# A change to a kernel

A Trainium2 kernel in Tile for eight cores. Each change is traced through the code before it is run; then its result is given, and at the end why.

## The inputs

From the reference program:

~~~python
D_MODEL = 1024
BATCH = 1
SEQ = 256
DEPTH = 1
D_MIX = D_MODEL
MOBA_HEADS = 8
MOBA_HEAD_DIM = 64
MOBA_WIDTH = MOBA_HEADS * MOBA_HEAD_DIM
MOBA_BLOCK = 256
MOBA_TOPK = 3
MOBA_QCHUNK = 128
ROPE_THETA = 500000.0
ROPE_DIM = MOBA_HEAD_DIM // 4
DN_HEADS = 4
DN_KEY_DIM = 128
DN_VAL_DIM = 128
DN_QK_WIDTH = DN_HEADS * DN_KEY_DIM
DN_WIDTH = DN_HEADS * DN_VAL_DIM
DN_CONV = 4
DN_CONV_CH = 2 * DN_QK_WIDTH + DN_WIDTH
DN_CHUNK = 64
IN_SPLITS = (MOBA_WIDTH, MOBA_WIDTH, MOBA_WIDTH, MOBA_WIDTH,
             DN_QK_WIDTH, DN_QK_WIDTH, DN_WIDTH, DN_WIDTH, DN_HEADS, DN_HEADS)
D_IN = sum(IN_SPLITS)
NORM_EPS = 1e-6
NEG_INF = -1e30
kernel_name = "hymba_moba_gated_deltanet_layer"
_drawn_inputs = setup_float32
def setup_float32(seed: int = 0) -> dict:
    key = jax.random.key(0)
    ks = jax.random.split(key, 12)
    f32 = jnp.float32
    nrm = lambda k_, shape: jax.random.normal(k_, shape, f32)
    x = nrm(ks[0], (BATCH, SEQ, D_MODEL))
    c = nrm(ks[1], (BATCH, D_MODEL))
    ada_w = nrm(ks[2], (DEPTH, D_MODEL, 3 * D_MODEL)) * (0.5 * D_MODEL ** -0.5)
    ada_b = 0.01 * nrm(ks[3], (DEPTH, 3 * D_MODEL))
    pre_norm_w = 1.0 + 0.02 * nrm(ks[4], (DEPTH, D_MODEL))
    post_norm_w = 1.0 + 0.02 * nrm(ks[5], (DEPTH, D_MODEL))
    w_in = nrm(ks[6], (DEPTH, D_MODEL, D_IN)) * D_MODEL ** -0.5
    conv_w = nrm(ks[7], (DEPTH, DN_CONV, DN_CONV_CH)) * DN_CONV ** -0.5
    a_log = jnp.log(jax.random.uniform(ks[8], (DEPTH, DN_HEADS), f32, 1.0, 16.0))
    dt = jnp.exp(jax.random.uniform(ks[9], (DEPTH, DN_HEADS), f32, math.log(0.001), math.log(0.1)))
    dt_bias = dt + jnp.log(-jnp.expm1(-dt))
    dn_norm_w = 1.0 + 0.02 * nrm(ks[10], (DEPTH, DN_VAL_DIM))
    w_out = nrm(ks[11], (DEPTH, D_MIX, D_MODEL)) * D_MIX ** -0.5
    return {"x": x, "c": c, "ada_w": ada_w, "ada_b": ada_b, "pre_norm_w": pre_norm_w,
            "post_norm_w": post_norm_w, "w_in": w_in, "conv_w": conv_w, "a_log": a_log,
            "dt_bias": dt_bias, "dn_norm_w": dn_norm_w, "w_out": w_out}
def setup_float32(seed=0):
    import zlib
    import numpy as np
    out = dict(_drawn_inputs(seed))
    spreads = {}
    factors = {'ada_b': 4.716, 'pre_norm_w': 6.122, 'post_norm_w': 22.603, 'dn_norm_w': 27.97}
    for name, (base, spread) in spreads.items():
        noise = np.random.default_rng([zlib.crc32(name.encode()), seed]).standard_normal(out[name].shape)
        drawn = base * np.exp(spread * noise) if base else spread * noise
        out[name] = __import__('jax').numpy.asarray(drawn.astype(out[name].dtype))
    for name, factor in factors.items():
        out[name] = (out[name] * factor).astype(out[name].dtype)
    return out
def setup_inputs():
    return {k: jnp.asarray(v).astype(jnp.bfloat16) for k, v in setup_float32(0).items()}
~~~

## The kernel

This version passes the check below. Lines that stand in the diff are not repeated here, as marked.

~~~python
import numpy as np
import ml_dtypes
import concourse.bass as bass
from concourse import mybir
BF = mybir.dt.bfloat16
F32 = mybir.dt.float32
ACT = mybir.ActivationFunctionType
OP = mybir.AluOpType
AX = mybir.AxisListType
GROUPS = [list(range(8))]
NEG = -1e30
def input_shard_spec():
    eight = ("core_a", "core_b", "hbm")
    return {"c": (None, eight), "ada_w": (None, eight, None)}
def _consts():
    i = np.arange(128)
# ... lines 17 to 27 stand in the diff
    m_caus = np.where(r >= c, 0.0, NEG)
    i16 = ((i[:, None] % 16) == np.arange(16)[None, :]).astype(np.float64)
    perm = np.zeros((128, 128))
    for base in (0, 64):
        for a in range(8):
            perm[base + a + 8, base + a] = 1.0
            perm[base + a, base + a + 8] = 1.0
    blk = ((r % 32) == (c % 32)).astype(np.float64)
    t = np.arange(256, dtype=np.float64)
    inv = np.power(500000.0, -np.arange(0, 16, 2, dtype=np.float64) / 16.0)
    ang = t[None, :] * inv[:, None]
    cos = np.ones((128, 256))
    sin = np.zeros((128, 256))
    for base in (0, 64):
        cos[base : base + 8] = np.cos(ang)
# ... lines 43 to 49 stand in the diff
def kernel(tc, ins, outs):
    nc = tc.nc
    out = outs[0]
    ci, ca, cbm = _consts()
    ci_d = nc.inline_tensor(ci, name="ci")
    ca_d = nc.inline_tensor(ca, name="ca")
    cb_d = nc.inline_tensor(cbm, name="cbm")
    PE, DVE, SC, GP = nc.tensor, nc.vector, nc.scalar, nc.gpsimd
    ld = nc.sync.dma_start
    with tc.sbuf_pool(name="sb", bufs=1) as sb, tc.psum_pool(name="ps", bufs=1) as psp, tc.manual_schedule():
        bk = [psp.tile([128, 512], F32, name=f"bank{i}") for i in range(8)]
        def st(shape, dt=BF, name=None):
            return sb.tile(list(shape), dt, name=name)
        def mm(o, l, r, a=True, z=True, **kw):
            PE.matmul(o, lhsT=l, rhs=r, start=a, stop=z, **kw)
        def coll(out_t):
            h = tc.collective(replica_groups=GROUPS, shared_outs=[out_t], sems=1)
            return h, h.__enter__()
        ada = st([128, 3072], name="ada")
        ld(out=ada[:, 0:1024], in_=ins["ada_w"][0, :, 0:1024])
        c_sb = st([128, 1], name="c_sb")
        SC.dma_start(out=c_sb[:], in_=ins["c"][0, :].rearrange("(p o) -> p o", o=1))
        ld(out=ada[:, 1024:2048], in_=ins["ada_w"][0, :, 1024:2048])
        SC.preload_act_table_set("natural_log_exp_and_others")
        x_sb = st([128, 2, 1024], name="x_sb")
        xr = ins["x"][0, :, :].rearrange("(t p) d -> p t d", p=128)
        ld(out=x_sb[:, 0, :], in_=xr[:, 0, :])
        ld(out=x_sb[:, 1, :], in_=xr[:, 1, :])
        Ic = st([128, 128], name="Ic")
        ld(out=Ic[:], in_=ci_d[:, :])
        I = Ic[:]
        pid = nc.sync.partition_id()
        par = pid % 2
        hd = pid // 2
        h128 = hd * 128
# ... lines 85 to 92 stand in the diff
        w3 = st([128, 8, 192], name="w3")
        wo = st([128, 8, 1024], name="wo")
        xg = st([128, 256], name="xg")
        mhalf = st([128, 2], F32, name="mhalf")
        GP.memset(mhalf[:], -0.5)
        phalf = st([128, 2], F32, name="phalf")
# ... lines 99 to 106 stand in the diff
        gh128 = ghd * 128
        dpar = DVE.partition_id() % 2
        rows = st([44, 128], name="rows")
        cw3 = ins["conv_w"][0, :, :].rearrange("t (g n) -> t g n", g=3)
        GP.dma_start(out=rows[0:12, :], in_=cw3[:, :, bass.ds(gh128, 128)])
        GP.dma_start(out=rows[12:36, :], in_=ins["ada_b"][0, :].rearrange("(m p) -> m p", p=128))
        GP.dma_start(out=rows[36:44, :], in_=ins["pre_norm_w"][0, :].rearrange("(m p) -> m p", p=128))
# ... lines 114 to 128 stand in the diff
        SC.activation(ec[:], c_sb[:], ACT.Exp, scale=-1.0)
        DVE.tensor_scalar(ec[:], ec[:], 1.0, None, OP.add)
        DVE.reciprocal(ec[:], ec[:])
        scb = st([128, 1], name="scb")
        DVE.tensor_tensor(scb[:], ec[:], c_sb[:], OP.mult)
        pmod = bk[4]
# ... lines 135 to 140 stand in the diff
        rsx = st([128, 2], F32, name="rsx")
        lnx = st([128, 2], F32, name="lnx")
        dgx = st([128, 2, 128], name="dgx")
        def xsq(t):
            SC.activation(junk[:], x_sb[:, t, 0:512], ACT.Square, accum_out=ssx[:, 2 * t : 2 * t + 1])
            DVE.scalar_tensor_tensor(
                junk2[:], x_sb[:, t, 512:1024], 1.0, x_sb[:, t, 512:1024], OP.mult, OP.mult,
                accum_out=ssx[:, 2 * t + 1 : 2 * t + 2],
            )
        def xadd(t):
            DVE.tensor_tensor(lnx[:, t : t + 1], ssx[:, 2 * t : 2 * t + 1], ssx[:, 2 * t + 1 : 2 * t + 2], OP.add)
        def xln(t):
            l1 = lnx[:, t : t + 1]
            SC.activation(l1, l1, ACT.Ln, scale=1.0 / 1024, bias=epsx[:])
            SC.activation(rsx[:, t : t + 1], l1, ACT.Exp, scale=-0.5)
        def xdg(t):
            DVE.tensor_scalar(dgx[:, t, :], I, rsx[:, t : t + 1], None, OP.mult)
            for c in range(8):
# ... lines 159 to 165 stand in the diff
        warm(bk[7], 5)
        inc = cc1.remote_dma_broadcast_einops(mall[:], mpart[:], remote_sem=cc1.sems[0], repeat="R p f -> S p R f")
        first = ld(out=w1[:, 0:4, 0:128], in_=wr[:, 0:4, bass.ds(h128 + 2560, 128)])
        tc.add_manual_dep(
            first.ins, hold.ins.name,
# ... lines 171 to 178 stand in the diff
        ld(out=w1[:, :, 128:256], in_=wr[:, :, bass.ds(h128 + 2048, 128)])
        ld(out=w3[:, :, 0:64], in_=wr[:, :, bass.ds(pid * 64 + 1024, 64)])
        ld(out=w3[:, :, 64:128], in_=wr[:, :, bass.ds(pid * 64 + 1536, 64)])
        ld(out=w3[:, :, 128:192], in_=wr[:, :, bass.ds(pid * 64 + 3584, 64)])
        ld(out=ada[:, 2048:3072], in_=ins["ada_w"][0, :, 2048:3072])
        wsrc = ins["w_out"][0, :, :].rearrange("(s r p) n -> s p r n", s=2, p=64)
        ld(out=wo[0:64, :, :], in_=wsrc[0])
        ld(out=wo[64:128, :, :], in_=wsrc[1])
        for g in range(4):
            ld(out=xg[32 * g : 32 * g + 32, :], in_=ins["x"][0, bass.ds(pid * 32, 32), 256 * g : 256 * g + 256])
        cc1.wait_inc(cc1.sems[0], inc, acquire=[mall[:]])
        h1.__exit__(None, None, None)
        msum = st([128, 16], F32, name="msum")
        prow = bk[4][:, 64:108]
        mm(prow, rows[:], I[0:44, 0:44])
        pc = st([128, 44], F32, name="pc")
        xadd(0)
        xsq(1)
        xln(0)
        xadd(1)
        xdg(0)
        xln(1)
        DVE.tensor_copy(pc[:], prow)
        xdg(1)
        DVE.tensor_reduce(msum[:], mall[:].rearrange("p r f -> p f r"), AX.X, OP.add)
        DVE.tensor_tensor(msum[:], msum[:], pc[:, 12:28], OP.add)
        DVE.scalar_tensor_tensor(msum[:, 8:16], msum[:, 8:16], 1.0, pc[:, 36:44], OP.add, OP.mult)
        dgw = st([128, 12, 128], name="dgw")
        for g3 in (1, 2):
            for t in range(4):
                j = 3 * t + g3
                GP.tensor_scalar(dgw[:, j, :], I, pc[:, j : j + 1], None, OP.mult)
# ... lines 211 to 226 stand in the diff
        def conv(o, j):
# ... lines 228 to 304 stand in the diff
        mm(pA[:, 128:256], k1, k1)
        mm(pA[:, 256:384], k1, k0)
        ksq = st([128, 256], name="ksq")
        DVE.tensor_tensor(ksq[:], kT, kT, OP.mult)
# ... lines 309 to 338 stand in the diff
            DVE.scalar_tensor_tensor(T[:, b, :], pAd[:, b, :], s_(b), DTIN[:, b, :], OP.mult, OP.mult)
# ... lines 340 to 420 stand in the diff
                MT[:, b, :].rearrange("p (a j) -> p a j", j=16),
                RT8[:, b, :].unsqueeze(1).to_broadcast([128, 8, 16]),
# ... lines 423 to 477 stand in the diff
        DVE.tensor_copy(gpart[:], pgt)
        inc = cc2.remote_dma_broadcast_einops(gall[:], gpart[:], remote_sem=cc2.sems[0], repeat="R p f -> S p R f")
        cc2.wait_inc(cc2.sems[0], inc, acquire=[gall[:]])
        h2.__exit__(None, None, None)
        oall = st([128, 8, 32], name="oall")
        h3, cc3 = coll(oall[:])
        cf32 = st([128, 256], F32, name="cf32")
        GP.tensor_copy(cf32[:, 0:128], I)
        GP.tensor_copy(cf32[:, 128:256], BLK)
        IF, BLKF = cf32[:, 0:128], cf32[:, 128:256]
        dnw = st([128, 64], name="dnw")
        GP.dma_start(out=dnw[:], in_=ins["dn_norm_w"][:, bass.ds(gpar * 64, 64)].to_broadcast([128, 64]))
        pnw = st([128, 256], name="pnw")
        for g in range(4):
            GP.dma_start(
# ... lines 493 to 573 stand in the diff
        fall = st([128, 8, 256], name="fall")
        h4 = tc.collective(replica_groups=GROUPS, shared_outs=[fall[:]], sems=2)
# ... lines 576 to 582 stand in the diff
                    py[32 * g4 : 32 * g4 + 32, 0:256], oall[:, r, :], wo[:, r, 256 * g4 : 256 * g4 + 256],
                    r == 0, r == 7, tile_position=(0, 32 * g4),
                )
        ysq = st([128, 1], F32, name="ysq")
        jy = st([128, 256], F32, name="jy")
        SC.activation(jy[:], py[:, 0:256], ACT.Square, accum_out=ysq[:])
        pys = bk[3]
        mm(pys[:, 0:1], BLKF, ysq[:])
        ry = st([128, 1], F32, name="ry")
        SC.activation(ry[:], pys[:, 0:1], ACT.Ln, scale=1.0 / 1024, bias=epsx[:])
        SC.activation(ry[:], ry[:], ACT.Exp, scale=-0.5)
        yg = st([128, 256], F32, name="yg")
        DVE.tensor_tensor(yg[:], py[:, 0:256], gp[:], OP.mult)
        fin = st([128, 256], name="fin")
        od = out[0, :, :].rearrange("(r t) n -> t r n", t=32)
        DVE.scalar_tensor_tensor(fin[:], yg[:], ry[:], xg[:], OP.mult, OP.add)
        incs = []
        for hf in range(2):
            s64 = slice(64 * hf, 64 * hf + 64)
            incs.append(
                cc4.remote_dma_broadcast_einops(
                    fall[s64], fin[s64, :], remote_sem=cc4.sems[hf], repeat="R p f -> S p R f"
                )
            )
        for hf in range(2):
            s64 = slice(64 * hf, 64 * hf + 64)
            cc4.wait_inc(cc4.sems[hf], incs[hf], acquire=[fall[s64]])
            for g in (2 * hf, 2 * hf + 1):
                e = nc.sync if g % 2 == 0 else SC
                e.dma_start(out=od[:, :, 256 * g : 256 * g + 256], in_=fall[32 * g : 32 * g + 32, :, :])
        h4.__exit__(None, None, None)
~~~

## The check

Each version is built for the chip and then run in the instruction-level simulator with its race detector on. The run must end, and the outputs must be finite and agree with the reference within bounds. A version can fail by a data race, a semaphore race, a deadlock, NaN or inf, wrong values, a read of memory that it has not written, or a refusal by the build. The simulator fills memory that was never written with NaN and refuses most reads of bytes that still belong to an earlier tile. Tile gives a tile its slot at its first write; tiles of one tag take their slots in the order in which the code first writes them, while other ready work may be reordered; a deadlock over slots is found when the kernel is built. The race detector takes semaphore waits and drains, with what follows from them, as order. Queue order serves between TensorE's matmuls and transposes, except in the row-tile case below; on another engine it does not order a compute instruction's write after an earlier compute instruction's read, whatever the distance. It also counts as data races, when nothing orders them, two engines on one PSUM bank and 32-partition quadrant, reads included; two matmuls from different row tiles of one tiling mode into one bank and quadrant; and two Pool instructions in which different Q7 cores both read or both write the same 16 partitions, the cores being counted from each operand's start partition. A wait on an engine's compute instruction covers its earlier compute instructions. Most reads of SBUF or PSUM bytes last written under another tensor's name are refused, padding included.

## Change 1, to the kernel above

~~~diff
--- before.py
+++ after.py
@@ -17,11 +17,8 @@
     r, c = i[:, None], i[None, :]
     ident = np.eye(128)
     upper = (r <= c).astype(np.float64)
-    ones = np.ones((128, 128))
     same = (r // 16) == (c // 16)
     bd = same.astype(np.float64)
-    m_u = np.where(r <= c, 0.0, NEG)
-    m_s = np.where(r > c, 0.0, -NEG)
     m_in = (same & (r > c)).astype(np.float64)
     m_int = (same & (r < c)).astype(np.float64)
     m_off = (~same & (r > c)).astype(np.float64)
@@ -43,7 +40,7 @@
         cos[base + 8 : base + 16] = np.cos(ang)
         sin[base : base + 8] = -np.sin(ang)
         sin[base + 8 : base + 16] = np.sin(ang)
-    a = np.concatenate([upper, upper, ones, ones, m_u, m_s, m_in, m_int, m_off, bd, i16], axis=1)
+    a = np.concatenate([upper, 1.0 - upper, -upper, m_in, m_int, m_off, bd, i16], axis=1)
     b = np.concatenate([m_caus, perm, blk, cos, sin], axis=1)
     f = lambda z: z.astype(ml_dtypes.bfloat16)
     return f(ident), f(a), f(b)
@@ -85,8 +82,7 @@
         wr = ins["w_in"][0, :, :].rearrange("(c p) n -> p c n", p=128)
         wg = st([128, 8, 5], name="wg")
         ld(out=wg[:], in_=wr[:, :, bass.ds(hd + 4096, 5)])
-        A = st([128, 1296], name="A")
-        ld(out=A[:, 0:768], in_=ca_d[:, 0:768])
+        A = st([128, 912], name="A")
         Bc = st([128, 896], name="Bc")
         w1 = st([128, 8, 384], name="w1")
         w2 = st([128, 8, 128], name="w2")
@@ -99,8 +95,13 @@
         GP.memset(phalf[:], 0.5)
         epsx = st([128, 1], F32, name="epsx")
         GP.memset(epsx[:], 1e-6)
+        one1 = st([128, 1], name="one1")
+        GP.memset(one1[:], 1.0)
+        ONE1 = one1[:]
         pad = st([128, 3, 259], name="pad")
         GP.memset(pad[:, :, 0:3], 0.0)
+        mall = st([128, 8, 16], F32, name="mall")
+        h1, cc1 = coll(mall[:])
         gpid = GP.partition_id()
         gpar = gpid % 2
         ghd = gpid // 2
@@ -114,15 +115,9 @@
         adt = st([128, 2], name="adt")
         GP.dma_start(out=adt[:, 0:1], in_=ins["a_log"][:, bass.ds(ghd, 1)].to_broadcast([128, 1]))
         GP.dma_start(out=adt[:, 1:2], in_=ins["dt_bias"][:, bass.ds(ghd, 1)].to_broadcast([128, 1]))
-        mall = st([128, 8, 16], F32, name="mall")
-        h1, cc1 = coll(mall[:])
-        UPP, UU1, UU = A[:, 128:256], A[:, 128:512], A[:, 0:256]
-        UU_1 = A[:, 0:384]
-        ONES = A[:, 256:384]
-        M_U, M_S = A[:, 512:640], A[:, 640:768]
-        M_IN, M_INT, M_OFF, BD = A[:, 768:896], A[:, 896:1024], A[:, 1024:1152], A[:, 1152:1280]
-        I16 = A[:, 1280:1296]
-        ONE1 = A[:, 256:257]
+        UPP, LOW, NUPP = A[:, 0:128], A[:, 128:256], A[:, 256:384]
+        M_IN, M_INT, M_OFF, BD = A[:, 384:512], A[:, 512:640], A[:, 640:768], A[:, 768:896]
+        I16 = A[:, 896:912]
         M_CAUS, PERM, BLK = Bc[:, 0:128], Bc[:, 128:256], Bc[:, 256:384]
         COS, SIN = Bc[:, 384:640], Bc[:, 640:896]
         ec = st([128, 1], F32, name="ec")
@@ -135,6 +130,7 @@
         for m in range(16):
             mm(pmod[:, m : m + 1], ada[:, 128 * m : 128 * m + 128], scb[:])
         mpart = st([128, 16], F32, name="mpart")
+        hold = DVE.tensor_copy(mpart[:], pmod[:, 0:16])
         ssx = st([128, 4], F32, name="ssx")
         junk = st([128, 512], F32, name="junk")
         junk2 = st([128, 512], F32, name="junk2")
@@ -159,7 +155,6 @@
                 o = 256 * (c % 2) + 128 * t
                 mm(bk[c // 2][:, o : o + 128], x_sb[:, t, 128 * c : 128 * c + 128], dgx[:, t, :])
         xsq(0)
-        hold = DVE.tensor_copy(mpart[:], pmod[:, 0:16])
         def warm(b, n):
             for _ in range(n):
                 mm(b[:], ada[:, 0:128], ada[:, 0:512])
@@ -171,8 +166,9 @@
             mybir.DependencyInfo(mybir.DependencyClass.Sync, mybir.DependencyReason.DATA), reason="order",
         )
         ld(out=w1[:, 4:8, 0:128], in_=wr[:, 4:8, bass.ds(h128 + 2560, 128)])
+        ld(out=A[:, 0:384], in_=ca_d[:, 0:384])
         ld(out=w1[:, :, 256:384], in_=wr[:, :, bass.ds(h128 + 3072, 128)])
-        ld(out=A[:, 768:1296], in_=ca_d[:, 768:1296])
+        ld(out=A[:, 384:912], in_=ca_d[:, 384:912])
         ld(out=w2[:, :, 0:64], in_=wr[:, :, bass.ds(pid * 64, 64)])
         ld(out=w2[:, :, 64:128], in_=wr[:, :, bass.ds(pid * 64 + 512, 64)])
         ld(out=Bc[:], in_=cb_d[:, :])
@@ -211,16 +207,25 @@
         hT = st([128, 8, 256], name="hT")
         pg = bk[5]
         pk, pv, pq = bk[6][:, 0:256], bk[7][:, 0:256], bk[7][:, 256:512]
-        for c in range(8):
+        nea = st([128, 1], F32, name="nea")
+        SC.activation(nea[:], adt[:, 0:1], ACT.Exp)
+        dtf = st([128, 1], F32, name="dtf")
+        GP.tensor_copy(dtf[:], adt[:, 1:2])
+        GP.tensor_scalar(nea[:], nea[:], -1.0, None, OP.mult)
+        order = [0, 2, 1, 3, 4, 6, 5, 7]
+        for n, c in enumerate(order):
             src = bk[c // 2][:, 256 * (c % 2) : 256 * (c % 2) + 256]
             sc, sh = msum[:, 8 + c : 9 + c], msum[:, c : c + 1]
-            if c % 2 == 0:
+            if n % 2 == 0:
                 DVE.tensor_scalar(hT[:, c, :], src, sc, sh, OP.mult, OP.add)
             else:
                 SC.activation(hT[:, c, :], src, ACT.Identity, scale=sc, bias=sh)
             for t in range(2):
-                mm(pg[:, 8 * t : 8 * t + 5], hT[:, c, 128 * t : 128 * t + 128], wg[:, c, :], c == 0 and t == 0, c == 7 and t == 1)
-            mm(pk, w1[:, c, 0:128], hT[:, c, :], c == 0, c == 7)
+                mm(
+                    pg[:, 8 * t : 8 * t + 5], hT[:, c, 128 * t : 128 * t + 128], wg[:, c, :],
+                    n == 0 and t == 0, n == 7 and t == 1,
+                )
+            mm(pk, w1[:, c, 0:128], hT[:, c, :], n == 0, n == 7)
         def proj_f(p, w, lo, c0=0, c1=8):
             for c in range(c0, c1):
                 mm(p, w[:, c, lo : lo + 128], hT[:, c, :], c == 0, c == 7)
@@ -228,77 +233,50 @@
             for t in range(4):
                 mm(o, dgw[:, 3 * t + [2, 1, 0][j], :], pad[:, j, t : t + 256], t == 0, t == 3)
         proj_f(pv, w1, 256)
-        SC.copy(pad[:, 1, 3:259], pk)
-        ck, cv, cq = bk[4][:, 0:256], bk[6][:, 0:256], bk[7][:, 0:256]
-        conv(ck, 1)
-        ea = st([128, 1], F32, name="ea")
-        SC.activation(ea[:], adt[:, 0:1], ACT.Exp)
-        dtf = st([128, 1], F32, name="dtf")
-        DVE.tensor_copy(dtf[:], adt[:, 1:2])
+        ck, cv, cq = bk[4][:, 0:256], bk[6][:, 0:256], bk[7][:, 256:512]
         pgv = pg[:, 0:16].rearrange("p (t f) -> p t f", t=2)
         u = st([128, 2], F32, name="u")
         DVE.tensor_scalar(u[:], pgv[:, :, 4], dtf[:], None, OP.add)
         au = st([128, 2], F32, name="au")
         DVE.scalar_tensor_tensor(au[:], u[:], -1.0, u[:], OP.mult, OP.max)
+        DVE.tensor_copy(pad[:, 1, 3:259], pk)
+        conv(ck, 1)
         beta = st([128, 2], F32, name="beta")
         SC.activation(beta[:], pgv[:, :, 0], ACT.Exp, scale=-1.0)
         SC.activation(au[:], au[:], ACT.Exp, scale=-1.0)
         SC.activation(au[:], au[:], ACT.Ln, bias=1.0)
         SC.preload_act_table_set("exp_and_others")
         g = st([128, 2], F32, name="g")
-        for t in range(4):
-            DVE.tensor_scalar(dgw[:, 3 * t, :], I, pc[:, 3 * t : 3 * t + 1], None, OP.mult)
         DVE.scalar_tensor_tensor(g[:], u[:], 0.0, au[:], OP.max, OP.add)
-        DVE.tensor_scalar(g[:], g[:], ea[:], -1.0, OP.mult, OP.mult)
         gh = st([128, 2], name="gh")
         gl = st([128, 2], name="gl")
         DVE.tensor_copy(gh[:], g[:])
         DVE.tensor_tensor(gl[:], g[:], gh[:], OP.subtract)
         DVE.tensor_copy(pad[:, 0, 3:259], pv)
+        for t in range(4):
+            DVE.tensor_scalar(dgw[:, 3 * t, :], I, pc[:, 3 * t : 3 * t + 1], None, OP.mult)
         DVE.tensor_scalar(beta[:], beta[:], 1.0, None, OP.add)
         DVE.reciprocal(beta[:], beta[:])
-        pC = bk[5][:, 16:18]
-        for i, gg in enumerate((gh, gl)):
-            mm(pC[:, 0:1], UPP, gg[:, 0:1], i == 0, i == 1)
-        for i, gg in enumerate((gh, gl)):
-            mm(pC[:, 1:2], ONES, gg[:, 0:1], i == 0, False)
-            mm(pC[:, 1:2], UPP, gg[:, 1:2], False, i == 1)
-        gc = st([128, 4], F32, name="gc")
-        DVE.tensor_copy(gc[:, 0:2], pC)
-        DVE.tensor_scalar(gc[:, 2:4], gc[:, 0:2], -1.0, None, OP.mult)
-        pG2, pG = bk[1], bk[0]
-        for i, gg in enumerate((gh, gl)):
-            mm(pG2[:, 0:384], gg[:, 0:1].to_broadcast([128, 128]), UU_1, i == 0, False)
-            mm(pG2[:, 256:384], gg[:, 1:2].to_broadcast([128, 128]), UPP, False, False)
-        mm(pG2[:, 0:128], I, M_S, False, False)
-        mm(pG2[:, 256:384], I, M_S, False, True)
-        for i, gg in enumerate((gh, gl)):
-            mm(pG[:, 0:384], gg[:, 0:1].to_broadcast([128, 128]), UU1, i == 0, False)
-            mm(pG[:, 128:384], gg[:, 1:2].to_broadcast([128, 128]), UU, False, False)
-        mm(pG[:, 0:128], I, M_U, False, False)
-        mm(pG[:, 256:384], I, M_U, False, True)
+        wide = lambda z: z.to_broadcast([128, 128])
+        pX, pY = bk[1], bk[0]
+        for b in range(2):
+            o = pX[:, 128 * b : 128 * b + 128]
+            for i, gg in enumerate((gh, gl)):
+                mm(o, wide(gg[:, b : b + 1]), UPP, i == 0, False)
+                mm(o, NUPP, wide(gg[:, b : b + 1]), False, i == 1)
         conv(cv, 0)
-        pm = bk[5][:, 256:512]
-        proj_f(pm, w2, 0)
         th = [st([128, 256], F32, name=f"th{j}") for j in range(3)]
         act = st([128, 3, 256], name="act")
         vT, kT, qT = act[:, 0, :], act[:, 1, :], act[:, 2, :]
-        def silu2(j, c):
-            SC.activation(th[j][:], c, ACT.Tanh, scale=0.5)
-            DVE.scalar_tensor_tensor(act[:, j, :], th[j][:], 1.0, c, OP.add, OP.mult)
-        silu2(1, ck)
-        DS = st([128, 3, 128], name="DS")
-        DSf = DS[:].rearrange("p a b -> p (a b)")
-        SC.activation(DSf[:, 0:128], pG2[:, 0:128], ACT.Exp, bias=gc[:, 0:1], scale=-1.0)
-        SC.activation(DSf[:, 128:384], pG2[:, 128:384], ACT.Exp, bias=gc[:, 1:2], scale=-1.0)
-        DT = st([128, 3, 128], name="DT")
-        DTf = DT[:].rearrange("p a b -> p (a b)")
-        SC.activation(DTf[:, 0:256], pG[:, 0:256], ACT.Exp, bias=gc[:, 2:3])
-        SC.activation(DTf[:, 256:384], pG[:, 256:384], ACT.Exp, bias=gc[:, 3:4])
-        bc2 = lambda m: m.unsqueeze(1).to_broadcast([128, 2, 128])
-        DIN = st([128, 2, 128], name="DIN")
-        DTIN = st([128, 2, 128], name="DTIN")
-        DOFF = st([128, 2, 128], name="DOFF")
+        aX = st([128, 256], F32, name="aX")
+        aX1 = st([128, 256], F32, name="aX1")
+        DVE.tensor_scalar(aX1[:], pX[:, 0:256], -1.0, None, OP.mult)
+        DVE.tensor_tensor(aX[:], pX[:, 0:256], aX1[:], OP.max)
+        SC.activation(th[1][:], ck, ACT.Tanh, scale=0.5)
+        E = st([128, 2, 128], name="E")
+        fl = lambda z: z.rearrange("p a b -> p (a b)")
+        SC.activation(fl(E[:]), aX[:], ACT.Exp, scale=nea[:])
+        DVE.scalar_tensor_tensor(kT, th[1][:], 1.0, ck, OP.add, OP.mult)
         pA = bk[2]
         k0, k1 = kT[:, 0:128], kT[:, 128:256]
         mm(pA[:, 0:128], k0, k0)
@@ -309,30 +287,20 @@
         pS = bk[3][:, 64:66]
         for t in range(2):
             mm(pS[:, t : t + 1], ksq[:, 128 * t : 128 * t + 128], ONE1)
-        qk = st([128, 256], name="qk")
-        SC.copy(qk[:], pm)
-        SC.activation(th[0][:], cv, ACT.Tanh, scale=0.5)
-        rt = st([128, 256], name="rt")
-        qc = st([128, 256], name="qc")
-        mq = st([64, 256], name="mq")
-        mk = st([64, 256], name="mk")
-        proj_f(pq, w1, 128)
-        prm = bk[5][:, 0:256]
-        mm(prm, PERM, qk[:])
-        ptm = bk[0][:, 0:384]
-        def proj_t(t, c0=0, c1=8):
-            for c in range(c0, c1):
-                mm(ptm[:, 192 * t : 192 * t + 192], hT[:, c, 128 * t : 128 * t + 128], w3[:, c, :], c == 0, c == 7)
-        DVE.tensor_tensor(DIN[:], DS[:, 0::2, :], bc2(M_IN), OP.mult)
+        bc2 = lambda m: m.unsqueeze(1).to_broadcast([128, 2, 128])
+        DIN = st([128, 2, 128], name="DIN")
+        DTIN = st([128, 2, 128], name="DTIN")
+        DOFF = st([128, 2, 128], name="DOFF")
+        DVE.tensor_tensor(DIN[:], E[:], bc2(M_IN), OP.mult)
+        DVE.tensor_tensor(DTIN[:], E[:], bc2(M_INT), OP.mult)
         sk = st([128, 2], F32, name="sk")
         K = st([128, 2, 128], name="K1")
         T = st([128, 2, 128], name="T1")
         pAd = pA[:, 0:256].rearrange("p (a b) -> p a b", a=2)
+        DVE.tensor_scalar(sk[:], pS, 4e-6, None, OP.add)
         DVE.tensor_tensor(K[:], pAd, DIN[:], OP.mult)
-        DVE.tensor_scalar(sk[:], pS, 4e-6, None, OP.add)
         ss = st([128, 2], F32, name="ss")
         DVE.reciprocal(ss[:], sk[:])
-        DVE.tensor_tensor(DTIN[:], DT[:, 0::2, :], bc2(M_INT), OP.mult)
         DVE.scalar_tensor_tensor(ss[:], ss[:], -1.0, beta[:], OP.mult, OP.mult)
         s_ = lambda b: ss[:, b : b + 1]
         for b in range(2):
@@ -340,81 +308,85 @@
         bs = st([128, 2], F32, name="bs")
         GP.tensor_scalar(bs[:], sk[:], 0.25, None, OP.mult)
         GP.tensor_tensor(bs[:], bs[:], phalf[:], OP.pow)
-        GP.tensor_tensor(qc[:], qk[:], COS, OP.mult)
-        DVE.tensor_tensor(rt[:], prm, SIN, OP.mult)
-        fl = lambda z: z.rearrange("p a b -> p (a b)")
-        RTp = [bk[3][:, 0:32], bk[3][:, 32:64]]
-        def tk_mm(p, T, K, wantT=True):
+        for i, gg in enumerate((gh, gl)):
+            mm(pY[:, 0:128], UPP, wide(gg[:, 1:2]), i == 0, False)
+            mm(pY[:, 0:128], wide(gg[:, 0:1]), LOW, False, i == 1)
+        for i, gg in enumerate((gh, gl)):
+            mm(pY[:, 128:256], LOW, wide(gg[:, 0:1]), i == 0, False)
+            mm(pY[:, 128:256], wide(gg[:, 1:2]), UPP, False, i == 1)
+        DX = st([128, 256], name="DX")
+        SC.activation(th[0][:], cv, ACT.Tanh, scale=0.5)
+        SC.activation(DX[:], pY[:, 0:256], ACT.Exp, scale=nea[:])
+        pm = bk[5][:, 256:512]
+        proj_f(pm, w2, 0)
+        qk = st([128, 256], name="qk")
+        SC.copy(qk[:], pm)
+        bT, bK, bR, bY = bk[1], bk[4], bk[3], bk[2]
+        def tk_mm(T, K, wantT=True):
             for b in range(2):
-                mm(p[:, 256 + 128 * b : 384 + 128 * b], T[:, b, :], K[:, b, :])
+                mm(bK[:, 128 * b : 128 * b + 128], T[:, b, :], K[:, b, :])
             if wantT:
-                for b in range(2):
-                    mm(p[:, 128 * b : 128 * b + 128], K[:, b, :], T[:, b, :])
-        def rt_mm(i, K, RT):
-            p = RTp[i % 2]
+                mm(bK[:, 256:384], K[:, 1, :], T[:, 1, :])
+                mm(bT[:, 0:128], K[:, 0, :], T[:, 0, :])
+        def tk_ev(i):
+            K = st([128, 2, 128], name=f"K{i}")
+            T = st([128, 2, 128], name=f"T{i}")
+            SC.copy(fl(K[:]), bK[:, 0:256])
+            DVE.tensor_scalar(T[:, 0, :], bT[:, 0:128], s_(0), None, OP.mult)
+            SC.activation(T[:, 1, :], bK[:, 256:384], ACT.Copy, scale=s_(1))
+            return T, K
+        def rt_mm(K, RT):
             for b in range(2):
-                mm(p[:, 16 * b : 16 * b + 16], K[:, b, :], RT(b))
-            return p
-        def rt_ev(p, RT, nm):
+                mm(bR[:, 16 * b : 16 * b + 16], K[:, b, :], RT(b))
+        def rt_ev(RT, nm):
             r = st([128, 2, 16], name=nm)
             for b in range(2):
-                DVE.scalar_tensor_tensor(r[:, b, :], p[:, 16 * b : 16 * b + 16], s_(b), RT(b), OP.mult, OP.add)
+                DVE.scalar_tensor_tensor(r[:, b, :], bR[:, 16 * b : 16 * b + 16], s_(b), RT(b), OP.mult, OP.add)
             return r
-        def tk_ev(p, i):
-            K = st([128, 2, 128], name=f"K{i}")
-            T = st([128, 2, 128], name=f"T{i}")
-            SC.copy(fl(K[:]), p[:, 256:512])
-            DVE.tensor_scalar(T[:, 0, :], p[:, 0:128], s_(0), None, OP.mult)
-            SC.activation(T[:, 1, :], p[:, 128:256], ACT.Copy, scale=s_(1))
-            return T, K
-        tk_mm(bk[4], T, K)
-        pr = rt_mm(1, K, lambda b: I16)
-        T2, K2 = tk_ev(bk[4], 2)
+        tk_mm(T, K)
+        rt_mm(K, lambda b: I16)
+        prm = bk[5][:, 0:256]
+        mm(prm, PERM, qk[:])
+        proj_f(pq, w1, 128, 0, 4)
+        T2, K2 = tk_ev(2)
+        RT1 = rt_ev(lambda b: I16, "RT1")
+        qc = st([128, 256], name="qc")
+        GP.tensor_tensor(qc[:], qk[:], COS, OP.mult)
+        DVE.tensor_tensor(DOFF[:], E[:], bc2(M_OFF), OP.mult)
+        rt = st([128, 256], name="rt")
+        DVE.tensor_tensor(rt[:], prm, SIN, OP.mult)
+        tk_mm(T2, K2)
+        rt_mm(K2, lambda b: RT1[:, b, :])
+        proj_f(pq, w1, 128, 4, 8)
+        T4, K4 = tk_ev(4)
+        RT2 = rt_ev(lambda b: RT1[:, b, :], "RT2")
         SC.copy(pad[:, 2, 3:259], pq)
-        RT1 = rt_ev(pr, lambda b: I16, "RT1")
+        KO = st([128, 2, 128], name="KO")
+        BKt = st([128, 3, 128], name="BKt")
+        mq = st([64, 256], name="mq")
+        mk = st([64, 256], name="mk")
+        DVE.scalar_tensor_tensor(vT, th[0][:], 1.0, cv, OP.add, OP.mult)
         DVE.tensor_tensor(mq[:], qc[0:64, :], rt[0:64, :], OP.add)
+        tk_mm(T4, K4, False)
+        rt_mm(K4, lambda b: RT2[:, b, :])
+        conv(cq, 2)
+        pV = bk[6][:, 0:256]
+        for t in range(2):
+            mm(pV[:, 128 * t : 128 * t + 128], vT[:, 128 * t : 128 * t + 128], I)
+        K8 = st([128, 2, 128], name="K8")
+        SC.copy(fl(K8[:]), bK[:, 0:256])
+        RT4 = rt_ev(lambda b: RT2[:, b, :], "RT4")
         DVE.tensor_tensor(mk[:], qc[64:128, :], rt[64:128, :], OP.add)
-        tk_mm(bk[1], T2, K2)
-        pr = rt_mm(2, K2, lambda b: RT1[:, b, :])
-        og = st([128, 2, 128], name="og")
-        P = st([128, 384], name="P")
-        mx = st([128, 2], F32, name="mx")
-        sm = st([128, 2], F32, name="sm")
+        DVE.tensor_tensor(KO[:], pAd, DOFF[:], OP.mult)
+        for t in range(2):
+            SC.activation(BKt[:, t, :], pV[:, 128 * t : 128 * t + 128], ACT.Copy, scale=bs[:, t : t + 1])
+        rt_mm(K8, lambda b: RT4[:, b, :])
         sp = bk[5]
         for t in range(2):
             lo, n = 128 * t, 128 * (t + 1)
             mm(sp[:, lo : lo + n], mq[:, 128 * t : 128 * t + 128], mk[:, 0:n], True, False)
             mm(sp[:, lo + n - 128 : lo + n], I, M_CAUS, False, True)
-        T4, K4 = tk_ev(bk[1], 4)
-        RT2 = rt_ev(pr, lambda b: RT1[:, b, :], "RT2")
-        KO = st([128, 2, 128], name="KO")
-        BKt = st([128, 3, 128], name="BKt")
-        DVE.tensor_tensor(DOFF[:], DS[:, 0::2, :], bc2(M_OFF), OP.mult)
-        DVE.tensor_tensor(KO[:], pAd, DOFF[:], OP.mult)
-        DVE.scalar_tensor_tensor(vT, th[0][:], 1.0, cv, OP.add, OP.mult)
-        tk_mm(bk[4], T4, K4, False)
-        pr = rt_mm(3, K4, lambda b: RT2[:, b, :])
-        pV = bk[6][:, 0:256]
-        for t in range(2):
-            mm(pV[:, 128 * t : 128 * t + 128], vT[:, 128 * t : 128 * t + 128], I)
-        conv(cq, 2)
-        K8 = st([128, 2, 128], name="K8")
-        SC.copy(fl(K8[:]), bk[4][:, 256:512])
-        RT4 = rt_ev(pr, lambda b: RT2[:, b, :], "RT4")
-        for t in range(2):
-            lo, n = 128 * t, 128 * (t + 1)
-            DVE.tensor_reduce(mx[:, t : t + 1], sp[:, lo : lo + n], AX.X, OP.max)
-        DVE.tensor_scalar(mx[:], mx[:], -0.125, None, OP.mult)
-        for t in range(2):
-            lo, n = 128 * t, 128 * (t + 1)
-            SC.activation(
-                P[:, lo : lo + n], sp[:, lo : lo + n], ACT.Exp, bias=mx[:, t : t + 1], scale=0.125,
-                accum_out=sm[:, t : t + 1],
-            )
-        DVE.tensor_tensor(BKt[:, 2, :], pA[:, 256:384], DS[:, 1, :], OP.mult)
-        pr = rt_mm(4, K8, lambda b: RT4[:, b, :])
-        proj_t(0)
-        RT8 = rt_ev(pr, lambda b: RT4[:, b, :], "RT8")
+        RT8 = rt_ev(lambda b: RT4[:, b, :], "RT8")
         MT = st([128, 2, 128], name="MT")
         for b in range(2):
             DVE.tensor_tensor(
@@ -423,55 +395,67 @@
                 BD.rearrange("p (a j) -> p a j", j=16),
                 OP.mult,
             )
-        for t in range(2):
-            SC.activation(BKt[:, t, :], pV[:, 128 * t : 128 * t + 128], ACT.Copy, scale=bs[:, t : t + 1])
-        def y_mm(p, T, Y, add):
-            for lo, n, b in ((0, 128, 0), (128, 256, 1)):
+        DVE.tensor_tensor(BKt[:, 2, :], pA[:, 256:384], DX[:, 0:128], OP.mult)
+        SC.activation(th[2][:], cq, ACT.Tanh, scale=0.5)
+        def y_mm(T, Y, add):
+            for o, lo, n, b in ((bR[:, 0:128], 0, 128, 0), (bY[:, 0:256], 128, 256, 1)):
                 if add:
-                    mm(p[:, lo : lo + n], I, Y[:, lo : lo + n], True, False)
-                mm(p[:, lo : lo + n], T[:, b, :], Y[:, lo : lo + n], not add, True)
-        def ev(i, p, py, wantK):
+                    mm(o, I, Y[:, lo : lo + n], True, False)
+                mm(o, T[:, b, :], Y[:, lo : lo + n], not add, True)
+        def n_mm(l, r):
+            for b in range(2):
+                mm(bT[:, 128 * b : 128 * b + 128], l[:, b, :], r[:, b, :])
+        def nk_mm(l, r):
+            for b in range(2):
+                mm(bK[:, 128 * b : 128 * b + 128], l[:, b, :], r[:, b, :])
+        def ev(i, wantK):
             NT = st([128, 2, 128], name=f"NT{i}")
             Y = st([128, 384], name=f"Y{i}")
             NK = None
             if wantK:
                 NK = st([128, 2, 128], name=f"NK{i}")
-                SC.copy(fl(NK[:]), p[:, 256:512])
+                SC.copy(fl(NK[:]), bK[:, 0:256])
             for b in range(2):
-                DVE.tensor_scalar(NT[:, b, :], p[:, 128 * b : 128 * b + 128], s_(b), None, OP.mult)
-            SC.copy(Y[:, 128:384], py[:, 128:384])
-            DVE.tensor_copy(Y[:, 0:128], py[:, 0:128])
+                DVE.tensor_scalar(NT[:, b, :], bT[:, 128 * b : 128 * b + 128], s_(b), None, OP.mult)
+            SC.copy(Y[:, 128:384], bY[:, 0:256])
+            DVE.tensor_copy(Y[:, 0:128], bR[:, 0:128])
             return NT, NK, Y
-        p = bk[1]
-        for b in range(2):
-            mm(p[:, 128 * b : 128 * b + 128], KO[:, b, :], MT[:, b, :])
-        for b in range(2):
-            mm(p[:, 256 + 128 * b : 384 + 128 * b], MT[:, b, :], KO[:, b, :])
-        y_mm(bk[4], MT, fl(BKt[:]), False)
+        ptm = bk[0][:, 0:384]
+        def proj_t(t):
+            for c in range(8):
+                mm(ptm[:, 192 * t : 192 * t + 192], hT[:, c, 128 * t : 128 * t + 128], w3[:, c, :], c == 0, c == 7)
+        n_mm(KO, MT)
+        nk_mm(MT, KO)
+        y_mm(MT, fl(BKt[:]), False)
+        proj_t(0)
+        NT, NK, Y = ev(1, True)
+        P = st([128, 384], name="P")
+        mx = st([128, 2], F32, name="mx")
+        sm = st([128, 2], F32, name="sm")
+        for t in range(2):
+            lo, n = 128 * t, 128 * (t + 1)
+            DVE.tensor_reduce(mx[:, t : t + 1], sp[:, lo : lo + n], AX.X, OP.max)
+        DVE.tensor_scalar(mx[:], mx[:], -0.125, None, OP.mult)
+        n_mm(NK, NT)
+        nk_mm(NT, NK)
+        y_mm(NT, Y, True)
         proj_t(1)
-        NT, NK, Y = ev(1, p, bk[4], True)
-        ptv = ptm.rearrange("p (t f) -> p t f", t=2)
-        gz = st([128, 2, 128], name="gz")
-        mvs = st([128, 2, 64], name="mvs")
-        thg = st([128, 2, 128], F32, name="thg")
-        SC.activation(th[2][:], cq, ACT.Tanh, scale=0.5)
+        NT2, NK2, Y2 = ev(2, True)
+        for t in range(2):
+            lo, n = 128 * t, 128 * (t + 1)
+            SC.activation(
+                P[:, lo : lo + n], sp[:, lo : lo + n], ACT.Exp, bias=mx[:, t : t + 1], scale=0.125,
+                accum_out=sm[:, t : t + 1],
+            )
         DVE.scalar_tensor_tensor(qT, th[2][:], 1.0, cq, OP.add, OP.mult)
-        tk_mm(bk[2], NT, NK)
-        y_mm(bk[3], NT, Y, True)
-        pPT = bk[6]
-        for j in range(3):
-            mm(pPT[:, 128 * j : 128 * j + 128], P[:, 128 * j : 128 * j + 128], I)
-        NT2, NK2, Y2 = ev(2, bk[2], bk[3], True)
-        PmT = st([128, 384], name="PmT")
-        DVE.tensor_copy(PmT[:], pPT[:, 0:384])
         qsq = st([128, 256], name="qsq")
         GP.tensor_tensor(qsq[:], qT, qT, OP.mult)
-        SC.activation(thg[:], ptv[:, :, 64:192], ACT.Tanh, scale=0.5)
-        DVE.tensor_copy(mvs[:], ptv[:, :, 0:64])
-        DVE.scalar_tensor_tensor(gz[:], thg[:], 1.0, ptv[:, :, 64:192], OP.add, OP.mult)
+        DTm = st([128, 3, 128], name="DTm")
+        GP.tensor_tensor(DTm[:, 0::2, :], E[:], bc2(UPP), OP.mult)
+        GP.tensor_copy(DTm[:, 1, :], DX[:, 128:256])
         gall = st([128, 8, 8], F32, name="gall")
         h2, cc2 = coll(gall[:])
-        pgt = bk[0][:, 400:408]
+        pgt = bk[5][:, 480:488]
         for m in range(8):
             mm(pgt[:, m : m + 1], ada[:, 2048 + 128 * m : 2048 + 128 * m + 128], scb[:])
         gpart = st([128, 8], F32, name="gpart")
@@ -493,81 +477,93 @@
                 out=pnw[32 * g : 32 * g + 32, :],
                 in_=ins["post_norm_w"][:, 256 * g : 256 * g + 256].to_broadcast([32, 256]),
             )
-        p = bk[1]
-        for b in range(2):
-            mm(p[:, 128 * b : 128 * b + 128], NK2[:, b, :], NT2[:, b, :])
-        y_mm(bk[4], NT2, Y2, True)
+        n_mm(NK2, NT2)
+        y_mm(NT2, Y2, True)
         pP = bk[7][:, 0:384]
         mm(pP[:, 0:256], k0, qT)
         mm(pP[:, 256:384], k1, qT[:, 128:256])
-        NT4, _, Y4 = ev(3, p, bk[4], False)
-        GP.tensor_scalar(dnw[:], dnw[:], -0.5, None, OP.mult)
-        GP.tensor_tensor(gz[:, :, 64:128], gz[:, :, 64:128], dnw[:].unsqueeze(1).to_broadcast([128, 2, 64]), OP.mult)
-        p = bk[2]
-        mm(p[:, 0:128], I, Y4[:, 0:128], True, False)
-        mm(p[:, 0:128], NT4[:, 0, :], Y4[:, 0:128], False, True)
-        mm(p[:, 128:256], Y4[:, 256:384], I, True, False)
-        mm(p[:, 128:256], Y4[:, 256:384], NT4[:, 1, :], False, True)
-        mm(p[:, 256:384], I, Y4[:, 128:256], True, False)
-        mm(p[:, 256:384], NT4[:, 1, :], Y4[:, 128:256], False, True)
+        pPT = bk[6]
+        for j in range(3):
+            mm(pPT[:, 128 * j : 128 * j + 128], P[:, 128 * j : 128 * j + 128], I)
+        NT4, _, Y4 = ev(3, False)
+        ptv = ptm.rearrange("p (t f) -> p t f", t=2)
+        gz = st([128, 2, 128], name="gz")
+        mvs = st([128, 2, 64], name="mvs")
+        thg = st([128, 2, 128], F32, name="thg")
+        SC.activation(thg[:], ptv[:, :, 64:192], ACT.Tanh, scale=0.5)
+        PT = st([128, 384], name="PT")
+        PmT = st([128, 384], name="PmT")
+        SC.copy(PmT[:], pPT[:, 0:384])
+        mm(bR[:, 0:128], I, Y4[:, 0:128], True, False)
+        mm(bR[:, 0:128], NT4[:, 0, :], Y4[:, 0:128], False, True)
+        mm(bY[:, 0:128], Y4[:, 256:384], I, True, False)
+        mm(bY[:, 0:128], Y4[:, 256:384], NT4[:, 1, :], False, True)
+        mm(bY[:, 128:256], I, Y4[:, 128:256], True, False)
+        mm(bY[:, 128:256], NT4[:, 1, :], Y4[:, 128:256], False, True)
         U1 = st([128, 128], name="U1")
         ZY = st([128, 256], name="ZY")
-        PT = st([128, 384], name="PT")
-        SC.copy(ZY[:], p[:, 128:384])
-        DVE.tensor_scalar(U1[:], p[:, 0:128], s_(0), None, OP.mult)
-        DVE.tensor_tensor(PT[:], pP, DTf, OP.mult)
-        pS2 = bk[6][:, 0:2]
+        SC.copy(ZY[:], bY[:, 0:256])
+        DVE.tensor_tensor(PT[:], pP, fl(DTm[:]), OP.mult)
+        DVE.tensor_scalar(U1[:], bR[:, 0:128], s_(0), None, OP.mult)
+        SC.preload_act_table_set("natural_log_exp_and_others")
+        pS2 = bk[5][:, 0:2]
         for t in range(2):
             mm(pS2[:, t : t + 1], qsq[:, 128 * t : 128 * t + 128], ONE1)
-        pom = bk[0]
+        bU = bT
+        mm(bU[:, 0:128], I, ZY[:, 128:256], True, False)
+        mm(bU[:, 0:128], ZY[:, 0:128], U1[:], False, True)
+        po = [bk[4], bk[3]]
+        mm(po[0][:, 0:128], PT[:, 0:128], U1[:])
+        mm(po[1][:, 0:128], PT[:, 128:256], U1[:], True, False)
+        U2 = st([128, 128], name="U2")
+        DVE.tensor_scalar(U2[:], bU[:, 0:128], s_(1), None, OP.mult)
+        mm(po[1][:, 0:128], PT[:, 256:384], U2[:], False, True)
+        og = st([128, 2, 128], name="og")
+        fo = st([128, 2], F32, name="fo")
+        jk = st([128, 128], F32, name="jk")
+        eo = st([128, 2], F32, name="eo")
+        DVE.tensor_copy(mvs[:], ptv[:, :, 0:64])
+        DVE.scalar_tensor_tensor(gz[:], thg[:], 1.0, ptv[:, :, 64:192], OP.add, OP.mult)
+        pom = bk[6]
         for t in range(2):
             for j in range(t + 1):
                 mm(
                     pom[:, 64 * t : 64 * t + 64], PmT[:, 128 * (t + j) : 128 * (t + j) + 128], mvs[:, j, :],
                     j == 0, j == t,
                 )
+        DVE.tensor_scalar(eo[:], pS2, 4e-6, 1.28e-4, OP.add, OP.mult)
+        GP.tensor_scalar(dnw[:], dnw[:], -0.5, None, OP.mult)
+        GP.tensor_tensor(gz[:, :, 64:128], gz[:, :, 64:128], dnw[:].unsqueeze(1).to_broadcast([128, 2, 64]), OP.mult)
         DVE.tensor_scalar(sm[:], sm[:], 2.0, None, OP.mult)
         DVE.reciprocal(sm[:], sm[:])
-        mm(bk[3][:, 0:128], I, ZY[:, 128:256], True, False)
-        mm(bk[3][:, 0:128], ZY[:, 0:128], U1[:], False, True)
-        po = [bk[4], bk[1]]
-        mm(po[0][:, 0:128], PT[:, 0:128], U1[:])
-        mm(po[1][:, 0:128], PT[:, 128:256], U1[:], True, False)
-        U2 = st([128, 128], name="U2")
-        DVE.tensor_scalar(U2[:], bk[3][:, 0:128], s_(1), None, OP.mult)
-        mm(po[1][:, 0:128], PT[:, 256:384], U2[:], False, True)
+        gsum = st([128, 8], F32, name="gsum")
+        DVE.tensor_reduce(gsum[:], gall[:].rearrange("p r f -> p f r"), AX.X, OP.add)
         for t in range(2):
             DVE.scalar_tensor_tensor(
                 og[:, t, 0:64], pom[:, 64 * t : 64 * t + 64], sm[:, t : t + 1], gz[:, t, 0:64], OP.mult, OP.mult
             )
-        fo = st([128, 2], F32, name="fo")
-        jk = st([128, 128], F32, name="jk")
-        eo = st([128, 2], F32, name="eo")
-        DVE.tensor_scalar(eo[:], pS2, 4e-6, 1.28e-4, OP.add, OP.mult)
-        gsum = st([128, 8], F32, name="gsum")
-        DVE.tensor_reduce(gsum[:], gall[:].rearrange("p r f -> p f r"), AX.X, OP.add)
         DVE.tensor_tensor(gsum[:], gsum[:], pc[:, 28:36], OP.add)
-        pgb = bk[2]
+        pgb = bk[7]
         gv = gsum[:].rearrange("p (g u) -> p u g", u=2)
         grep = st([128, 2, 4, 32], F32, name="grep")
+        for t in range(2):
+            SC.activation(jk[:], po[t][:, 0:128], ACT.Square, accum_out=fo[:, t : t + 1])
+            SC.activation(fo[:, t : t + 1], fo[:, t : t + 1], ACT.Ln, scale=1.0 / 128, bias=eo[:, t : t + 1])
+            SC.activation(fo[:, t : t + 1], fo[:, t : t + 1], ACT.Exp, scale=-0.5)
+        pOT = [bk[2], bk[0]]
+        payload = st([128, 8, 32], name="payload")
         for uu in range(2):
-            DVE.tensor_copy(grep[:, uu, :, :], gv[:, uu, :].unsqueeze(2).to_broadcast([128, 4, 32]))
+            GP.tensor_copy(grep[:, uu, :, :], gv[:, uu, :].unsqueeze(2).to_broadcast([128, 4, 32]))
             mm(pgb[:, 128 * uu : 128 * uu + 128], grep[:, uu, :, :].rearrange("p a b -> p (a b)"), IF)
-        SC.preload_act_table_set("natural_log_exp_and_others")
-        for t in range(2):
-            SC.activation(jk[:], po[t][:, 0:128], ACT.Square, accum_out=fo[:, t : t + 1])
-        for t in range(2):
-            SC.activation(fo[:, t : t + 1], fo[:, t : t + 1], ACT.Ln, scale=1.0 / 128, bias=eo[:, t : t + 1])
-        SC.activation(fo[:], fo[:], ACT.Exp, scale=-0.5)
         for t in range(2):
             DVE.scalar_tensor_tensor(
                 og[:, t, 64:128], po[t][:, bass.ds(dpar * 64, 64)], fo[:, t : t + 1], gz[:, t, 64:128], OP.mult, OP.mult
             )
-        pOT = bk[6]
-        payload = st([128, 8, 32], name="payload")
-        for t in range(2):
-            mm(pOT[:, 128 * t : 128 * t + 128], og[:, t, :], I)
-        DVE.tensor_copy(payload[:].rearrange("p a b -> p (a b)"), pOT[:, 0:256])
+            mm(pOT[t][:, 0:128], og[:, t, :], I)
+            DVE.tensor_copy(
+                payload[:, 4 * t : 4 * t + 4, :].rearrange("p a b -> p (a b)"), pOT[t][:, 0:128]
+            )
+        warm(bk[1], 5)
         inc = cc3.remote_dma_broadcast_einops(oall[:], payload[:], remote_sem=cc3.sems[0], rearrange="R p S f -> S p R f")
         cc3.wait_inc(cc3.sems[0], inc, acquire=[oall[:]])
         h3.__exit__(None, None, None)
@@ -576,7 +572,7 @@
         cc4 = h4.__enter__()
         gp = st([128, 256], F32, name="gp")
         DVE.tensor_tensor(gp[:], pgb[:, 0:256], pnw[:], OP.mult)
-        py = bk[5]
+        py = bk[4]
         for r in range(8):
             for g4 in range(4):
                 mm(
~~~

### Trace

1. Hunks in order, no judgement.
 - `_consts`: `a` becomes `[upper, 1-upper, -upper, m_in, m_int, m_off, bd, i16]`; `A` shrinks to 912 columns and its first load moves behind the held `first` load.
 - New `one1`; `mall`/`coll` move up; `hold` moves before `ssx`.
 - hT loop gains `order`; `nea`, `dtf` are made on SC and GP; `g` loses its factor.
 - Decay is rebuilt: `pX` (bk[1]), `pY` (bk[0]), `aX1`, `aX`, `E`, `DX`, `DTm` replace `gc`, `DS`, `DT`.
 - `cq` moves to bk[7][:,256:512]; the doubling uses `bT, bK, bR, bY = bk[1], bk[4], bk[3], bk[2]`.
 - `pgt`, `pS2`, `pom`, `pgb`, `po`, `pOT`, `py` change banks; the table preload moves up; `warm(bk[1], 5)` is added.

2. Constant columns. Seven blocks of 128 give 896, plus 16 is 912. Views: UPP 0:128, LOW 128:256, NUPP 256:384, M_IN 384:512, M_INT to 640, M_OFF to 768, BD to 896, I16 896:912. The loads 0:384 and 384:912 cover everything. Old names `UU`, `ONES`, `M_U`, `M_S`: every printed use is removed with them. ONE1 is now filled by `GP.memset(one1[:], 1.0)`. The first reader of A is the `pX` matmul, issued after both loads in program order.

3. `hold`. `mpart` is allocated one line above it, pmod's 16 matmuls precede it, and `first` still names `hold.ins.name`. The broadcast reads `mpart` after that copy. The earlier `coll(mall[:])` precedes every use of `cc1`, and h1 exits before h2 enters. What enter emits is not printed; no wait of it is reordered against its matching increment in the printed lines.

4. hT loop by hand. n=0: c=0 on DVE, bank 0. n=1: c=2 on SC, bank 1. n=2: c=1 on DVE, bank 0. n=3: c=3 on SC, bank 1. n=7: c=7 on SC, bank 3. All eight c appear once. For `pg`, start is set only at n=0,t=0; the t=1 group at columns 8:13 finds its bits clear and overwrites, then both accumulate. Does a second start fall into bank 5 meanwhile? None: pk is bank 6. `pk` starts at n=0 and stops at n=7. `proj_f(pv, ...)` comes after the loop, so all hT slices exist.

5. Does the decay keep its sign and value? `g` is now softplus, positive; `nea` is exp(a_log) times -1. For `pX`, lhsT = wide(g), rhs = UPP gives G[n] at [m,n]; lhsT = NUPP, rhs = wide(g) gives -G[m]. So X = G[n]-G[m]. `aX` is max(X,-X), and E = exp(-A|X|), at most 1. For r>c this equals the old DS, for r<=c the old DT; M_IN, M_INT, M_OFF and UPP cut the sides. The old -1e30 masks are not needed, since the masks multiply finite numbers. The values agree.

6. Cross block. `pY[:, 0:128]`: G1[m] plus the sum of g0[k] over k>n, since LOW is r>c. That is the decay from n in block 0 to m in block 1, matching `pA[:, 256:384]` = k1ᵀk0. `pY[:, 128:256]` is the transpose and becomes `DTm[:, 1, :]`, against k0 by qT[:,128:256] in `pP`. The pairing holds. In both banks the groups run one after another, each starting once the earlier one is closed; the later start clears bits, not data, as the Trainium skill says under PSUM.

7. Operand legality. `aX1` reads PSUM once and writes SBUF; `aX` takes one PSUM and one SBUF input, respecting the limit of one PSUM tensor input per VectorE instruction. `nea` is an fp32 [128,1] scale. The GP operands added (`one1`, `dtf`, `adt`, `nea`, `DTm`, `grep`, E, UPP, DX, gv) are all SBUF and all start at partition 0, so the cores line up. No GP operand is in PSUM.

8. Activation tables. `nea` Exp, beta, au and its Ln precede the exp_and_others preload. After it come Tanh for th[1], th[0], th[2], thg, and Exp for E, DX, P. The moved natural_log preload follows `thg` and `SC.copy(ZY...)`; after it the printed functions are Square, Ln, Exp. Is any Tanh left behind it? `thg` is issued ahead of PmT, so no.

9. Doubling. Old K was TᵀK, old T was KᵀT. New: bK[0:256] = TᵀK, bK[256:384] = K1ᵀT1, bT[0:128] = K0ᵀT0; `tk_ev` reads exactly those. For i=2 and 4 the names K2,T2,K4,T4 are fresh. K8 reads bK[0:256], written with `wantT` False. Before the first `tk_mm`, bank 4 holds ck, read by the Tanh and kT; bank 1 holds pX, read by aX1 and aX. All those readers are issued earlier, so the tracked write-after-read order exists. bR has one buffer: `rt_mm(K2, RT1)` depends on RT1, whose evacuation reads bR first. `pS` at 64:66 is read into sk before.

10. Bank 2 as bY. Could `y_mm` overwrite pA too early? Readers are K, T, `KO`, `BKt[:, 2, :]`; all are issued before the first `y_mm`. y_mm writes Y[:,0:128] to bR and Y[:,128:384] to bY[0:256]; `ev` reads them back in that mapping. `n_mm(NK, NT)` and `nk_mm(NT, NK)` reproduce the removed `tk_mm(bk[2], NT, NK)`. The final triple puts the transposed block in bY[0:128] and the other in 128:256, as ZY expects.

11. Bank 7. `pq` and `cq` are the same bytes. `proj_f(pq, ..., 0, 4)` starts at c=0, `(..., 4, 8)` stops at c=7; between them the matmuls go to banks 4, 1 and 3, so no start clears bank 7. `SC.copy(pad[:, 2, 3:259], pq)` precedes `conv(cq, 2)`. pv was copied before. `pP` in 0:384 needs qT, which read cq; `pgb` follows PT.

12. Bank 5. pm 256:512 is copied to qk; prm 0:256 is read by rt; then sp covers 0:384 with its mask added to the closing 128 columns of each part. `pgt` at 480:488 starts after sp is complete, so cleared bits cost nothing. `pS2` overwrites 0:2 after the reduces and both P activations. Finished data only is lost.

13. Banks 6, 0, 3, 4 at the end. pV follows vT's read of cv; pPT follows BKt; pom follows PmT. ptm follows DX's read of pY; pOT[1] follows thg, mvs, gz. po[1] in bank 3 stays open until U2; no other matmul enters bank 3 there. po[0] in bank 4 follows NK2's copy. py in bank 4 follows og, and pys in bank 3 too. `warm` fills bank 1 after U2 read bU.

14. Payload. t=0 writes slots 0:4, t=1 slots 4:8, 128 columns each: complete. og[:,t,0:64] is written before both transposes. `eo`, `fo`, `sm` are written before their readers; DTm rows 0, 2 and 1 are all written before PT.

15. Weighing. No fault was found in values, banks or sources. The riskiest new access is `y_mm` writing bk[2] over pA, closed by `DVE.tensor_tensor(BKt[:, 2, :], pA[:, 256:384], DX[:, 0:128], OP.mult)` standing before it, whose result the same `y_mm` needs. Remaining doubt lies in the collective entry and in rounding. The forecast is a pass.

Verdict before the run: it passes the check (chance of passing: 88 in 100).

### Result

The version passed the check.

## Why change 1 passed

A near version read memory that it had not written, or went out of bounds:

~~~text
concourse.bass_interp.WorkerFailure: Worker process crashed during simulation: 1 (exit code 1), 2 (exit code 1), 3 (exit code 1), 4 (exit code 1), 5 (exit code 1), 6 (exit code 1), 7 (exit code 1), 8 (exit code 1)
Worker 1 raised RuntimeError: Attempt to read data for sbuf tensor pad_140 (id: 22) accessed memory that's partially uninitialized
(The other workers' errors are in this exception's `raised`, and on stderr.)
~~~

From that version to this one:

~~~diff
--- before.py
+++ after.py
@@ -235,5 +235,4 @@
         proj_f(pv, w1, 256)
         ck, cv, cq = bk[4][:, 0:256], bk[6][:, 0:256], bk[7][:, 256:512]
-        conv(ck, 1)
         pgv = pg[:, 0:16].rearrange("p (t f) -> p t f", t=2)
         u = st([128, 2], F32, name="u")
@@ -242,4 +241,5 @@
         DVE.scalar_tensor_tensor(au[:], u[:], -1.0, u[:], OP.mult, OP.max)
         DVE.tensor_copy(pad[:, 1, 3:259], pk)
+        conv(ck, 1)
         beta = st([128, 2], F32, name="beta")
         SC.activation(beta[:], pgv[:, :, 0], ACT.Exp, scale=-1.0)
@@ -254,4 +254,6 @@
         DVE.tensor_tensor(gl[:], g[:], gh[:], OP.subtract)
         DVE.tensor_copy(pad[:, 0, 3:259], pv)
+        for t in range(4):
+            DVE.tensor_scalar(dgw[:, 3 * t, :], I, pc[:, 3 * t : 3 * t + 1], None, OP.mult)
         DVE.tensor_scalar(beta[:], beta[:], 1.0, None, OP.add)
         DVE.reciprocal(beta[:], beta[:])
~~~

It holds because each moved read of `pad` still stands behind its writer, and each slice of `dgw` is written before its convolution. The place where the near version broke is the key convolution. `GP.memset(pad[:, :, 0:3], 0.0)` fills only columns 0 to 2 of each group. The other 256 come from `DVE.tensor_copy(pad[:, 1, 3:259], pk)`, which the change takes over from `SC.copy`. `conv(ck, 1)` reads `pad[:, j, t : t + 256]` for t from 0 to 3, that is columns 0:256 up to 3:259.

In this version `conv(ck, 1)` stands directly after that copy, so the dependency on the copy exists. In the near version it stood right after the line naming `ck, cv, cq`, ahead of the copy. Its first matmul meets 3 written columns and 253 unwritten ones, which fits "accessed memory that's partially uninitialized" for `pad_140`. The message names the tensor and not the instruction, but `conv` is the only printed reader of `pad`, and `conv(cv, 0)` and `conv(cq, 2)` stand behind their copies in both versions. That leaves `conv(ck, 1)`.

The diff mends a second fault, which the message does not report. The near version has no loop that writes `dgw[:, 3 * t, :]`, because the GP loop fills only `g3` 1 and 2. `conv(cq, 2)` reads exactly those four slices, so it too would have read unwritten memory.

The deciding rule is the check's, confirmed by the message: bytes never written may as a rule not be read by matmuls such as those of `conv`. A later write in program order does not make an earlier read wait for it. The kernel before the change was protected by `SC.copy(pad[:, 1, 3:259], pk)` standing ahead of `conv(ck, 1)`. What the near order would give on a chip is not run.

The trace in hindsight. The forecast was right. Steps 9, 10 and 11 carry most of it, closing the reuse of banks 1, 2, 3, 4 and 7.

The trace missed the place the near version broke. Step 11 tests `pad[:, 2, 3:259]` before `conv(cq, 2)` and says of pv only that it "was copied before"; no step sets `DVE.tensor_copy(pad[:, 1, 3:259], pk)` against `conv(ck, 1)`, though both moved. Nor does any step follow the moved loop that writes `dgw[:, 3 * t, :]` to its reader `conv(cq, 2)`.

Step 3 rests in part on the entry of the collective, which is not printed. The pass settles that doubt and the one on rounding in step 15 for the simulator only.

To carry over. When a change moves a convolution or the copy that fills its padded input, list the columns each tap reads and find, above the first tap, the writer of every one of them; a memset of the padding covers only the padding. Do the same for the weights that each tap reads.
